# Adaptive-norm hybrid block with RWKV branch, windowed attention and squared-ReLU MLP

A Trainium2 kernel in Tile, and a series of changes to it. Each change is traced through the code, then its result is given.

The kernel normalizes and modulates a 256-row input, projects it through `w_in`, runs an RWKV branch and an attention branch, merges them through sigmoid gates and `w_out`, and ends with an MLP. Large products split operands into `F32R` high and low parts and accumulate in PSUM tiles from the pools `mm` and `ax`, four one-bank slots each. In a loop over four parts, partial sums for `k`, `r`, `v`, `q` and some gates are kept in SBUF tiles listed in `rest`. The modulation, attention and RWKV work are Python generators in `bg`, `att` and `rw`, which `pulse()` advances by rates, so their instructions are written between those of the main products. Tile derives semaphores and slot order from that written order, and the set `spilled` keeps `rwkv` from writing its loads before the matching stores.

## The inputs

The reference program's inputs, by name, type and shape:

~~~text
x: float32 [1, 256, 2048]
c: float32 [1, 2048]
w_ada: float32 [1, 2048, 12288]
b_ada: float32 [1, 12288]
norm1_gain: float32 [1, 2048]
w_in: float32 [1, 2048, 8736]
b_in: float32 [1, 8736]
rwkv_mix: float32 [1, 3360]
rwkv_w0: float32 [1, 1024]
rwkv_w2: float32 [1, 64, 1024]
rwkv_a0: float32 [1, 1024]
rwkv_a2: float32 [1, 64, 1024]
rwkv_g2: float32 [1, 160, 1024]
rwkv_k_k: float32 [1, 1024]
rwkv_k_a: float32 [1, 1024]
rwkv_r_k: float32 [1, 16, 64]
rwkv_ln_w: float32 [1, 1024]
rwkv_ln_b: float32 [1, 1024]
attn_sinks: float32 [1, 16]
w_branch_rwkv: float32 [1, 1024, 2048]
w_branch_attn: float32 [1, 1024, 2048]
w_out: float32 [1, 2048, 2048]
norm2_gain: float32 [1, 2048]
w_up: float32 [1, 2048, 8192]
w_down: float32 [1, 8192, 2048]
final_gain: float32 [2048]
~~~

## The kernel

This version passes the check below. Parts that the changes do not touch are left out, as marked.

~~~python
import math
from contextlib import ExitStack
import numpy as np
import concourse.bass as bass
import concourse.tile as tile
from concourse import mybir
from concourse._compat import with_exitstack
F32 = mybir.dt.float32
F32R = mybir.dt.float32r
AF = mybir.ActivationFunctionType
ALU = mybir.AluOpType
AX = mybir.AxisListType
PSUM = bass.MemoryType.PSUM
P = 128
T = 256
D = 2048
KC = D // P
C = 1024
FFN = 4 * D
HQ = 16
WIN = 128
L = 64
RAWB = 3
NMM = 4
NSUM = 2
NG1 = 2
RATE_BG2 = 0.5
RATE_BG = 0.7
RATE_ADA = 1.0
RATE_ATT = 1.0
RATE_RW = 1.3
WAIT16 = 3
CSPLIT = 0
ASPLIT = 0
SEQ_ATT = 0
PE_SEGS = ()
NCH = T // L
NORM_EPS = 1e-6
GN_EPS = 64e-5
KAPPA = -math.exp(-0.5)
O_R, O_K, O_V, O_WD, O_GD = 0, 1024, 2048, 3072, 3200
O_Q, O_AK, O_GR, O_GA = 3360, 4384, 4640, 6688
K_ID, K_BO, K_MT, K_B2, K_LV, K_DI, K_RS, K_ON, K_I16 = 0, 128, 256, 384, 386, 450, 834, 1094, 1222
K_N = 1478
# ... lines 45 to 71 left out
def hybrid_block(ctx: ExitStack, tc, x, c, w_ada, b_ada, norm1_gain, w_in, b_in, rwkv_mix, rwkv_w0,
                 rwkv_w2, rwkv_a0, rwkv_a2, rwkv_g2, rwkv_k_k, rwkv_k_a, rwkv_r_k, rwkv_ln_w,
                 rwkv_ln_b, attn_sinks, w_branch_rwkv, w_branch_attn, w_out, norm2_gain, w_up,
                 w_down, final_gain, consts, out):
    nc = tc.nc
    V, S, G, TE = nc.vector, nc.scalar, nc.gpsimd, nc.tensor
    const = ctx.enter_context(tc.tile_pool(name="const", bufs=1))
    wp = ctx.enter_context(tc.tile_pool(name="wp", bufs=2))
    hp = ctx.enter_context(tc.tile_pool(name="hp", bufs=1))
    mm = ctx.enter_context(tc.tile_pool(name="mm", bufs=NMM, space=PSUM))
    ax = ctx.enter_context(tc.tile_pool(name="ax", bufs=8 - NMM, space=PSUM))
    uid = [0]
    def nm(s):
        uid[0] += 1
        return f"{s}_{uid[0]}"
    def ps_mm():
        return mm.tile([P, 512], F32, tag="mm", name=nm("mm"))
    def ps_ax():
        return ax.tile([P, 512], F32, tag="ax", name=nm("ax"))
    kt = const.tile([P, K_N], F32, name="kt")
    nc.sync.dma_start(kt[:, 0:P], consts[:, 0:P])
    ident = kt[:, K_ID:K_ID + P]
    bones = kt[:, K_BO:K_BO + P]
    ones = kt[:, K_ON:K_ON + P]
    colA = const.tile([P, P], F32, name="colA")
    colB = const.tile([P, 72], F32, name="colB")
    colC = const.tile([P, 96], F32, name="colC")
    cpad = const.tile([P, KC, 32], F32, name="cpad")
    omm = const.tile([P, 27], F32, name="omm")
    bom = const.tile([P, 27], F32, name="bom")
    sc1 = const.tile([P, KC], F32, name="sc1")
    sh1 = const.tile([P, KC], F32, name="sh1")
    sc2 = const.tile([P, KC], F32, name="sc2")
    sh2 = const.tile([P, KC], F32, name="sh2")
    gtc = const.tile([P, 2 * KC], F32, name="gtc")
    kam = const.tile([P, 8], F32, name="kam")
    sinkb = const.tile([P, HQ], F32, name="sinkb")
    A_BR, A_BL, A_BQ, A_BK, A_BG, A_MX, A_ML, A_G1, A_C = 0, 24, 27, 35, 37, 69, 93, 96, 112
    B_W0, B_A0, B_KK, B_KA, B_RK, B_LW, B_LB, B_G2 = 0, 8, 16, 24, 32, 40, 48, 56
    mx_ctx = ExitStack()
    mx = mx_ctx.enter_context(tc.tile_pool(name="mx", bufs=1, reuse_waits="tile"))
    def tl(tag, shape=(T,), bufs=1, dt=F32):
        return mx.tile([P] + list(shape), dt, tag=tag, bufs=bufs, name=nm(tag))
    def ada_tile(seg, part, q):
        t = wp.tile([P, 4, 512], F32, tag="raw", bufs=RAWB, name=nm("ada"))
        nc.sync.dma_start(t[:], w_ada[q * 512:(q + 1) * 512, seg * D + part * 512:seg * D + (part + 1) * 512]
                          .rearrange("(a p) n -> p a n", p=P))
        return t
    rowA = tl("vt", (P,), 2)
    rowB = tl("bt", (P,), 2)
    rowC = tl("kt", (P,), 2)
    rowc = tl("vt", (P,), 2)
    G.memset(rowA[:], 0.0)
    G.memset(cpad[:], 0.0)
    def rows(dst, r0, src, n):
        S.dma_start(dst[r0:r0 + n, :], src.rearrange("(a b) -> a b", b=P))
    nc.sync.dma_start(rowc[0:16, :], c.rearrange("(a b) -> a b", b=P))
    ahead = [ada_tile(1, 0, q) for q in range(RAWB)]
    xt = [tl("tt", (D,), 2) for _ in range(2)]
    for tb in range(2):
        nc.sync.dma_start(xt[tb][:], x[tb * P:(tb + 1) * P, :])
    nc.sync.dma_start(kt[:, P:], consts[:, P:])
    rows(rowA, A_G1, norm1_gain, 16)
    rows(rowC, 0, b_ada, 96)
    rows(rowA, A_BR, b_in[0:3328], 26)
    S.dma_start(rowA[26:27, 0:32], b_in[3328:3360].rearrange("(a b) -> a b", a=1))
    rows(rowA, A_BQ, b_in[O_Q:O_Q + 42 * P], 42)
    rows(rowA, A_MX, rwkv_mix[0:3328], 26)
    S.dma_start(rowA[95:96, 0:32], rwkv_mix[3328:3360].rearrange("(a b) -> a b", a=1))
    for r0, src, n in ((B_W0, rwkv_w0, 8), (B_A0, rwkv_a0, 8), (B_KK, rwkv_k_k, 8),
                       (B_KA, rwkv_k_a, 8), (B_RK, rwkv_r_k, 8), (B_LW, rwkv_ln_w, 8),
                       (B_LB, rwkv_ln_b, 8), (B_G2, norm2_gain, 16)):
        rows(rowB, r0, src, n)
    S.dma_start(sinkb[:], attn_sinks.rearrange("(a b) -> a b", a=1).broadcast_to([P, HQ]))
    pc = ps_ax()
    TE.transpose(pc[:, 0:KC], rowc[0:KC, :], kt[0:KC, K_ID:K_ID + KC])
    S.activation(cpad[:, :, 0], pc[:, 0:KC], AF.Sigmoid)
    V.tensor_tensor(cpad[:, :, 0], cpad[:, :, 0], pc[:, 0:KC], op=ALU.mult)
    for row, colt, n in ((rowA, colA, P), (rowC, colC, 96), (rowB, colB, 72)):
        pa = ps_ax()
        TE.transpose(pa[:, 0:n], row[0:n, :], kt[0:n, K_ID:K_ID + n])
        V.tensor_copy(colt[:], pa[:, 0:n])
    V.tensor_scalar(kam[:], colB[:, B_KA:B_KA + 8], -1.0, 1.0, op0=ALU.mult, op1=ALU.add)
    V.tensor_scalar(omm[:], colA[:, A_MX:A_MX + 27], -1.0, 1.0, op0=ALU.mult, op1=ALU.add)
    V.tensor_tensor(bom[:], omm[:], colA[:, 0:27], op=ALU.mult)
    def ada_sum(acc, n, dst, c0, seg, gain):
        ps = ps_ax()
        for j in range(n):
            TE.matmul(ps[:, j:j + 1], lhsT=acc[:, j * P:(j + 1) * P], rhs=ones[:, 0:1], start=True, stop=True)
        o = dst[:, c0:c0 + n]
        V.tensor_tensor(o, ps[:, 0:n], colC[:, seg * KC + c0:seg * KC + c0 + n], op=ALU.add)
        if gain is not None:
            V.scalar_tensor_tensor(o, in0=o, scalar=1.0, in1=gain[:, c0:c0 + n], op0=ALU.add, op1=ALU.mult)
    def ada_pe(seg, part, dst, gain):
        pg = ps_ax()
        for q in range(4):
            t = ahead.pop(0) if ahead else ada_tile(seg, part, q)
            for a in range(4):
                TE.matmul(pg[32 * a:32 * a + 32, :], lhsT=cpad[:, 4 * q + a, :], rhs=t[:, a, :],
                          start=(q == 0), stop=(q == 3))
            yield
        acc = wp.tile([P, 512], F32, tag="acc", bufs=2, name=nm("acc"))
        S.copy(acc[:], pg[:])
        ada_sum(acc, 4, dst, 4 * part, seg, gain)
    def ada_dve(seg, part, dst, gain):
        acc = wp.tile([P, 512], F32, tag="acc", bufs=2, name=nm("acc"))
        for q in range(4):
            t = ada_tile(seg, part, q)
            for a in range(4):
                ck = cpad[:, 4 * q + a, 0:1]
                if q == 0 and a == 0:
                    V.tensor_scalar(acc[:], t[:, a, :], ck, None, op0=ALU.mult)
                else:
                    V.scalar_tensor_tensor(acc[:], in0=t[:, a, :], scalar=ck, in1=acc[:],
                                           op0=ALU.mult, op1=ALU.add)
            yield
        ada_sum(acc, 4, dst, 4 * part, seg, gain)
    def ada_vec(seg, dst, gain=None):
        for part in range(4):
            yield from (ada_pe if seg in PE_SEGS else ada_dve)(seg, part, dst, gain)
    def drain(g):
        for _ in g:
            pass
    def rows_of(dst, wide, cols):
        V.tensor_copy(wide[:], cols.unsqueeze(2).broadcast_to([P, KC, P]))
        for j in range(4):
            ps = ps_ax()
            for i in range(4):
                TE.matmul(ps[:, i * P:(i + 1) * P], lhsT=wide[:, 4 * j + i, :], rhs=ident, start=True, stop=True)
            S.copy(dst[:, j * 512:(j + 1) * 512], ps[:])
# ... lines 202 to 204 left out
    def advance(queue):
        while queue:
            try:
                next(queue[0])
                return
            except StopIteration:
                queue.pop(0)
    def pulse():
        for n, queue in (("bg", bg), ("att", att), ("rw", rw)):
            owed[n] += rate[n]
            while owed[n] >= 1.0:
                owed[n] -= 1.0
                advance(queue)
    def finish(queue):
        while queue:
            advance(queue)
    def split(raw, n, width):
        step = max(1, 1024 // width)
        for a in range(0, n, step):
            m = min(step, n - a)
            hi = wp.tile([P, m, width], F32R, tag="whi", bufs=4, name=nm("whi"))
            lo = wp.tile([P, m, width], F32R, tag="wlo", bufs=4, name=nm("wlo"))
            S.copy(hi[:], raw[:, a:a + m, :])
            V.tensor_tensor(lo[:], raw[:, a:a + m, :], hi[:].bitcast(F32), op=ALU.subtract)
            yield a, m, hi, lo
    def feed(w, k0, nk, cols, blocks, xh, xl, begin, end):
        width = sum(m for _, _, m in blocks)
        raw = wp.tile([P, nk, width], F32, tag="raw", bufs=RAWB, name=nm("raw"))
# ... lines 233 to 247 left out
    def cols_product(w, kblocks, c0, widths, xh, xl):
        ps = ps_mm()
        for k0 in range(0, kblocks, 8):
            feed(w, k0, 8, [(c0, sum(widths))], [(ps, j, m) for j, m in enumerate(widths)], xh, xl, 0, kblocks - 1)
        return ps
    def rows_product(w, kb0, kblocks, c0, uh, ul):
        pss = [ps_mm(), ps_ax()]
        wv = w.rearrange("(kc p) n -> p kc n", p=P)
        for k0 in range(0, kblocks, 4):
            raw = wp.tile([P, 4, 512], F32, tag="raw", bufs=RAWB, name=nm("raw"))
# ... lines 258 to 269 left out
    sq = hp.tile([P, 8, T], F32, tag="hA0", name="sq")[:].rearrange("p a b -> p (a b)")
    xn_ = [tl("ar", (4, T), 2) for _ in range(2)] + [tl(n, (2, T), 2) for n in ("vt", "bt") for _ in range(2)]
    def xnT(k, n=1):
        t, o = (xn_[k // 4], k % 4) if k < 8 else (xn_[2 + (k - 8) // 2], k % 2)
        return t[:, o:o + n, :].rearrange("p a b -> p (a b)")
    def rstd_of(dst, ss, n, eps):
        V.tensor_scalar(dst, ss, 1.0 / n, eps, op0=ALU.mult, op1=ALU.add)
        S.activation(dst, dst, AF.Sqrt)
        V.reciprocal(dst, dst)
    for tb in range(2):
        S.activation(sq, xt[tb][:], AF.Square, accum_out=st_s[:, tb:tb + 1])
    rstd_of(st_s[:, 2:4], st_s[:, 0:2], D, NORM_EPS)
    S.activation(xt[0][:], xt[0][:], AF.Copy, scale=st_s[:, 2:3])
    V.tensor_scalar(xt[1][:], xt[1][:], st_s[:, 3:4], None, op0=ALU.mult)
    for k2 in range(KC // 2):
        ps = ps_ax()
        for i in range(2):
            for tb in range(2):
# ... lines 288 to 290 left out
    def halves(what):
        ts = [[hp.tile([P, 8, T], F32R, tag=f"{n}{i}", name=nm(what)) for i in range(2)] for n in ("hA", "hB")]
        return [(lambda k, t=t: t[k // 8][:, k % 8, :]) for t in ts]
    hA, hB = halves("h")
    def flat(t, g=0):
        return t[:, 2 * g:2 * g + 2, :].rearrange("p a b -> p (a b)")
    def modulated(part):
        gemv = ada_pe if part == 0 else ada_dve
        yield from gemv(1, part, sc1, colA[:, A_G1:A_G1 + KC])
        yield from gemv(0, part, sh1, None)
        for k in range(4 * part, 4 * part + 4):
            t = xnT(k)
            V.tensor_scalar(t, t, sc1[:, k:k + 1], sh1[:, k:k + 1], op0=ALU.mult, op1=ALU.add)
            S.copy(hA(k), t)
            V.tensor_tensor(hB(k), t, hA(k).bitcast(F32), op=ALU.subtract)
    e_l, e_k, e_r, e_v, e_kv, e_q = [ps_mm() for _ in range(NMM)] + [ps_ax() for _ in range(6 - NMM)]
    kept = ((e_l, O_WD, e_kv, O_AK), (e_k, O_K, e_r, O_R), (e_v, O_V, e_q, O_Q))
    q8 = const.tile([P, 8], F32, name="q8")
    V.tensor_scalar(q8[:], colA[:, A_BQ:A_BQ + 8], 0.125, None, op0=ALU.mult)
    grd = tc.dram_tile([16, P, 2 * T], F32, name="grd")
    qd = tc.dram_tile([4, P, 2 * T], F32, name="qd")
    rkvd = tc.dram_tile([6, P, 2 * T], F32, name="rkvd")
    sums = [(("k", 1), O_K + 256), (("r", 1), O_R + 256), (("v", 1), O_V + 256)] + \
           [(("q", i), O_Q + 256 * i) for i in range(1, 4)] + [(("g", g), O_GR + 256 * g) for g in range(NSUM)]
    t_s1 = tl("p4", (4, T), 2)
    t_s2 = tl("p4", (4, T), 2)
    rest = [(t, i) for t in [tl("tt", (8, T), 2) for _ in range(2)] for i in range(4)]
    rest = [(t_s1, 0), (t_s1, 1), (t_s2, 0), (t_s2, 1)] + rest
    def shifted(dst, ps, m, j):
        mix, om = colA[0:m, A_MX + j:A_MX + j + 1], omm[0:m, j:j + 1]
        S.activation(dst[:, 1:T], ps[:, 1:T], AF.Identity, bias=colA[0:m, j:j + 1], scale=om)
        S.activation(dst[:, 0:1], ps[:, 0:1], AF.Identity, bias=bom[0:m, j:j + 1], scale=om)
        V.scalar_tensor_tensor(dst[:, 1:T], in0=ps[:, 0:T - 1], scalar=mix, in1=dst[:, 1:T],
                               op0=ALU.mult, op1=ALU.add)
    tw = mx.tile([P, T], F32, name="tw")
    sgd = mx.tile([P, T], F32, name="sgd")
    sgd2 = mx.tile([32, T], F32, name="sgd2")
    HS = [slice(0, L), slice(L, 2 * L)]
    sbd = [[[mx.tile([P, P], F32, name=nm("sbd")) for _ in range(2)] for i in range(2)] for j in range(2)]
# ... lines 330 to 333 left out
    def c4(t):
        return t.rearrange("p (c t) -> p c t", c=NCH)
    def chunk(c):
        return slice(c * L, (c + 1) * L)
    def zipped(gens):
        gens = list(gens)
        while gens:
            for g in list(gens):
                try:
                    next(g)
                except StopIteration:
                    gens.remove(g)
            yield
    yrd = tc.dram_tile([4, P, T], F32, name="yrd")
    yr, spilled = {}, set()
    A_RKV = (("k", 8), ("r", 0), ("v", 16))
    def prep(ss, st, scr):
        j = ss % 2
        st["g4"] = g4 = tl("g4", (2, 8), 2)
        st["ar"] = ar = tl("ar", (2, NCH, 2, L), 2)
        st["tok"] = tok = {n: tl(n, (2, 2, P), 2) for n in ("vt", "bt", "kt")}
        st["bv"] = bv = tl("bv", (2, T), 2)
        for i in range(2):
            b = 2 * ss + i
            kT, rT, vT = [st["in"][:, n, i, :] for n in range(3)]
            p4 = tl("p4", (4 * T + NCH,), 2)
            aT, eN, kk = [p4[:, o * T:(o + 1) * T] for o in range(3)]
            eP = p4[:, 3 * T:].rearrange("p (c t) -> p c t", c=NCH)
            def col(o):
                return colB[:, o + b:o + b + 1]
            lw = tl("lw", (P,), 2)
            cl = slice(b * P, (b + 1) * P)
            nc.sync.dma_start(lw[0:L, :], rwkv_w2[:, cl])
            nc.sync.dma_start(lw[L:P, :], rwkv_a2[:, cl])
            p1 = ps_ax()
            TE.matmul(p1[:, 0:T], lhsT=lw[0:L, :], rhs=tw[0:L, :], start=True, stop=True)
            p2 = ps_ax()
            TE.matmul(p2[:, 0:T], lhsT=lw[L:P, :], rhs=tw[L:P, :], start=True, stop=True)
            G.memset(eP[:, :, 0:1], 0.0)
            S.activation(eP[:, :, 1:], c4(p1[:, 0:T]), AF.Sigmoid, bias=col(B_W0), scale=1.0)
            S.activation(aT, p2[:, 0:T], AF.Sigmoid, bias=col(B_A0), scale=1.0)
            yield
            S.activation(kk, kT, AF.Square, scale=col(B_KK))
            pn = ps_ax()
            for tb in range(2):
                TE.matmul(pn[:, 2 * tb:2 * tb + 2], lhsT=kk[:, tb * P:(tb + 1) * P], rhs=kt[:, K_B2:K_B2 + 2],
                          start=True, stop=True)
            rn = tl("rn", (4,), 2)
            V.tensor_scalar(rn[:], pn[:, 0:4], 1e-24, None, op0=ALU.max)
            S.activation(rn[:], rn[:], AF.Sqrt)
            V.reciprocal(rn[:], rn[:])
            rx = tl("yn", (4, L), 2)
            S.copy(rx[:], rn[:].unsqueeze(2).broadcast_to([P, 4, L]))
            cs = tl("cs", (NCH, L + 1), 2)
            V.tensor_tensor_scan(cs[:].rearrange("p c t -> p (c t)"), data0=kt[:, K_RS:K_RS + NCH * (L + 1)],
                                 data1=p4[:, 3 * T:], initial=0.0,
                                 op0=ALU.mult, op1=ALU.add)
            gi = g4[:, i, :]
            V.tensor_copy(gi[:, 0:NCH], cs[:, :, 32])
            V.tensor_tensor(cs[:], cs[:], gi[:, 0:NCH].unsqueeze(2).broadcast_to([P, NCH, L + 1]), op=ALU.subtract)
            S.activation(eP, cs[:], AF.Exp, scale=KAPPA)
            S.activation(c4(eN), cs[:, :, 1:], AF.Exp, scale=-KAPPA)
            V.tensor_tensor(gi[:, 4:7], cs[:, 0:3, L], gi[:, 1:4], op=ALU.add)
            S.activation(gi[:, 4:7], gi[:, 4:7], AF.Exp, scale=KAPPA)
            yield
            pn = ps_ax()
            for tb in range(2):
                TE.matmul(pn[:, tb * P:(tb + 1) * P],
                          lhsT=rx[:, 2 * tb:2 * tb + 2, :].rearrange("p a b -> p (a b)"), rhs=ident,
                          start=True, stop=True)
            V.scalar_tensor_tensor(kk, in0=kT, scalar=col(B_KK), in1=pn[:, 0:T], op0=ALU.mult, op1=ALU.mult)
            km = tl("km", (T,), 2)
            S.activation(km[:], aT, AF.Identity, bias=kam[:, b:b + 1], scale=col(B_KA))
            V.tensor_tensor(km[:], km[:], kT, op=ALU.mult)
            V.tensor_tensor(ar[:, i, :, 0, :], c4(kk), eP[:, :, 0:L], op=ALU.mult)
            bn = tl("cs", (T,), 2)
            V.scalar_tensor_tensor(bn[:], in0=kk, scalar=-1.0, in1=aT, op0=ALU.mult, op1=ALU.mult)
            V.tensor_tensor(bn[:], bn[:], eN, op=ALU.mult)
            ke = eN
            V.tensor_tensor(ke, km[:], eN, op=ALU.mult)
            V.tensor_tensor(ar[:, i, :, 1, :], c4(rT), eP[:, :, 1:], op=ALU.mult)
            V.scalar_tensor_tensor(km[:], in0=rT, scalar=col(B_RK), in1=km[:], op0=ALU.mult, op1=ALU.mult)
            yield
            while "sums" not in spilled:
                print("wait sums")
                yield
            if i == 0:
                st["tt"] = tt = tl("tt", (8, 2, P), 2)
            mt = kt[:, K_MT:K_MT + P].rearrange("p (o n) -> p o n", o=1).broadcast_to([P, NCH, P])
            for h in range(2):
                pT = ps_ax()
                for c in range(NCH):
                    cp, p = c // 2, c % 2
                    a2 = ar[HS[h], i, c].rearrange("p a b -> p (a b)")
                    for ty, src in ((0, bn[:]), (1, ke)):
                        o = (cp * 2 + ty) * P
                        TE.matmul(pT[HS[p], o:o + P], lhsT=src[HS[h], chunk(c)], rhs=a2, start=True, stop=True)
                u0 = 4 * i + 2 * h
                V.tensor_tensor(tt[:, u0:u0 + 2].rearrange("p u y n -> p (u y) n"),
                                pT[:].rearrange("p (c n) -> p c n", c=NCH), mt, op=ALU.mult)
            for p in range(2):
                nc.sync.dma_start(scr[j, p, 4 * i:4 * i + 4].rearrange("u s t -> s u t"),
                                  tt[HS[p], 4 * i:4 * i + 4, 0, 0:L])
            yield
            pbn = ps_ax()
            TE.matmul(pbn[:, 0:T], lhsT=bones, rhs=km[:], start=True, stop=True)
            V.tensor_tensor(bv[:, i, :], vT, pbn[:, 0:T], op=ALU.mult)
            for n, (src, dst) in enumerate(((bn[:], "bt"), (ke, "kt"), (vT, "vt"))):
                if n == 1:
                    pbn = ps_ax()
                o = (n + 1) % 2 * T
                for cp in range(2):
                    TE.transpose(pbn[:, o + cp * P:o + (cp + 1) * P], src[:, cp * P:(cp + 1) * P], ident)
                S.copy(tok[dst][:, i].rearrange("p a b -> p (a b)"), pbn[:, o:o + T])
            yield
    def inverse16(scr, dds):
# ... lines 450 to 458 left out
        tmp = tl("rs", (L,), 4)
        G.tensor_copy(x16[:, 0].rearrange("p a b -> p (a b)"), kt[:, K_I16:K_I16 + 256])
        yield
        for s in range(15):
            n, m = 15 - s, s + 1
            t_ = tmp[:, 0:n * m].rearrange("p (n m) -> p n m", m=m)
            G.tensor_tensor(t_, a16[:, s, m:16].unsqueeze(2).broadcast_to([P, n, m]),
                            x16[:, 0, s:s + 1, 0:m].broadcast_to([P, n, m]), op=ALU.mult)
            G.tensor_tensor(x16[:, 0, m:16, 0:m], x16[:, 0, m:16, 0:m], t_, op=ALU.add)
        G.tensor_copy(x16[:, 1], x16[:, 0].rearrange("p a b -> p b a"))
        scr2 = tc.dram_tile([2, 4, 2, 16, 256], F32, name=nm("scr2"))
# ... lines 470 to 480 left out
    def levels(st, dd):
        tt = st["tt"]
        W = dd[:, 8:12].rearrange("p a x n -> p (a x) n")
# ... lines 484 to 516 left out
    def chain(j, st, dd):
# ... lines 518 to 520 left out
        for c in range(NCH):
            cp, p = c // 2, c % 2
            R = HS[p]
# ... lines 524 to 576 left out
            yield
    def norm(ss, st):
        y = st["y"][:].rearrange("p i c n -> p i (c n)")
        for i in range(2):
            b = 2 * ss + i
# ... lines 582 to 586 left out
            rd = tl("rd", (NCH,), 2)
            V.tensor_scalar(rd[:], mv[:, :, 1], GN_EPS, None, op0=ALU.add)
            S.activation(rd[:], rd[:], AF.Sqrt)
            V.reciprocal(rd[:], rd[:])
# ... lines 591 to 597 left out
            yield
            pF = ps_ax()
            for cp in range(2):
                TE.transpose(pF[:, cp * P:(cp + 1) * P], y[:, i, cp * P:(cp + 1) * P], ident)
            TE.matmul(pF[:, T:], lhsT=lg[:, 0, :], rhs=sgd[:], start=True, stop=False)
            TE.matmul(pF[:, T:], lhsT=lg[0:32, 1, :], rhs=sgd2[:], start=False, stop=True)
            yo = tl("yn", (T,), 2)
            S.activation(yo[:], pF[:, 0:T], AF.Identity, bias=colB[:, B_LB + b:B_LB + b + 1],
                         scale=colB[:, B_LW + b:B_LW + b + 1])
            V.tensor_tensor(yo[:], yo[:], st["bv"][:, i, :], op=ALU.add)
            V.tensor_tensor(yo[:], yo[:], pF[:, T:], op=ALU.mult)
            if ss < 2:
                nc.sync.dma_start(yrd[b], yo[:])
            else:
                split_y(b, yo[:])
            yield
    def split_y(b, yo):
        S.copy(yr["hi"][:, b, :], yo)
        V.tensor_tensor(yr["lo"][:, b, :], yo, yr["hi"][:, b, :].bitcast(F32), op=ALU.subtract)
    def rwkv(in0, in1):
        inp, last = [in0, in1], []
        for ss in (0, 2):
            if ss:
                while len(spilled) < 7:
                    print("wait")
                    yield
                inp = [tl("in", (3, 2, T), 2) for _ in range(2)]
                for j in range(2):
                    for n in range(3):
                        nc.sync.dma_start(inp[j][:, n].rearrange("p a b -> p (a b)"), rkvd[3 * j + n])
            sts = [{"in": inp[j]} for j in range(2)]
            yield from zipped(last)
            scr = tc.dram_tile([2, 2, 8, L, L], F32, name=nm("scr"))
            yield from zipped(prep(ss + j, sts[j], scr) for j in range(2))
            dds = [tl("in", (12, 2, L), 2) for _ in range(2)]
            yield from inverse16(scr, dds)
            yield from zipped(levels(sts[j], dds[j]) for j in range(2))
            yield from zipped(chain(j, sts[j], dds[j]) for j in range(2))
            last = [norm(ss + j, sts[j]) for j in range(2)]
        yr["hi"] = tl("tt", (8, T), 2, F32R)
        yr["lo"] = tl("tt", (8, T), 2, F32R)
        y0 = tl("ar", (4, T), 2)
        nc.sync.dma_start(y0[:], yrd[:].rearrange("b p t -> p b t"))
# ... lines 641 to 644 left out
    kd = mx.tile([P, 2, T], F32, name="kd")
    vtok = mx.tile([P, 2, P], F32, name="vtok")
    yad = tc.dram_tile([8, P, T], F32, name="yad")
    def attention(qb, qT):
# ... lines 649 to 651 left out
        for hh in range(2):
            hs = slice(hh * L, (hh + 1) * L)
            ps = ps_ax()
            TE.matmul(ps[:, 0:P], lhsT=qT[hs, 0:P], rhs=kd[hs, kv, 0:P], start=True, stop=True)
            TE.matmul(ps[:, P:W3], lhsT=qT[hs, P:T], rhs=kd[hs, kv, :], start=True, stop=True)
            V.scalar_tensor_tensor(sT[:, hh, :], in0=kt[:, K_DI:K_DI + W3],
                                   scalar=-(2.0 ** (-(2 * qb + hh + 1) / 2.0)), in1=ps[:, 0:W3],
                                   op0=ALU.mult, op1=ALU.add)
        yield
        V.tensor_reduce(m[:, 0:2], sT[:, :, 0:P], axis=AX.X, op=ALU.max)
        V.tensor_reduce(m[:, 2:4], sT[:, :, P:W3], axis=AX.X, op=ALU.max)
        sk = sinkb[:, 2 * qb:2 * qb + 2].rearrange("p (o h) -> p o h", o=1).broadcast_to([P, 2, 2])
        def m2(i):
            return m[:, 4 * i:4 * i + 4].rearrange("p (o h) -> p o h", o=2)
# ... lines 666 to 704 left out
    def pair(q2, qT=None):
        if qT is None:
            qT = tl("qa", (2, T), 2)
            nc.sync.dma_start(flat(qT), qd[q2])
        two = [attention(2 * q2 + i, qT[:, i]) for i in range(2)]
        if SEQ_ATT:
            for g in two:
                yield from g
        else:
            yield from zipped(two)
# ... lines 715 to 745 left out
    drain(modulated(0))
    def gate_out(g, t, src):
        for i in range(2):
            bc = A_BG + 2 * g + i
            S.activation(t[:, i, :], src[:, i * T:(i + 1) * T], AF.Sigmoid, bias=colA[:, bc:bc + 1], scale=1.0)
        nc.sync.dma_start(grd[g], flat(t))
    for part in range(4):
        k0 = 4 * part
        if part < 3:
            bg.append(modulated(part + 1))
            rate["bg"] = RATE_ADA
        for p0, c0, p1, c1 in kept:
            feed(w_in, k0, 4, [(c0, 256), (c1, 256)], [(p, j, P) for p in (p0, p1) for j in range(2)],
                 hA, hB, 0, KC - 1)
        for g2 in range(0, len(sums), 2):
            two = sums[g2:g2 + 2]
            ps = [ps_ax() for _ in two]
            feed(w_in, k0, 4, [(c, 256) for _, c in two], [(p, j, P) for p in ps for j in range(2)],
                 hA, hB, k0, k0 + 3)
            for a, ((what, n), _) in enumerate(two):
                t, j = rest[g2 + a]
                o = flat(t, j)
                if part == 0:
                    S.copy(o, ps[a][:])
                else:
                    V.tensor_tensor(o, ps[a][:], o, op=ALU.add)
                if part == 3:
                    t = t[:, 2 * j:2 * j + 2, :]
                    if what == "g":
                        gate_out(n, t, o)
                    elif what == "q":
                        for j in range(2):
                            S.activation(t[:, j, :], t[:, j, :], AF.Identity, bias=q8[:, 2 * n + j:2 * n + j + 1],
                                         scale=0.125)
                        nc.sync.dma_start(qd[n], o)
            if part == 3 and g2 == 2:
                finish(bg)
                begin_heads()
                begin_attention()
                rate["rw"], rate["att"] = RATE_RW, RATE_ATT
        finish(bg)
    bg.append(ada_vec(2, gtc[:, 0:KC]))
    bg.append(ada_vec(4, sc2, colB[:, B_G2:B_G2 + KC]))
    bg.append(ada_vec(3, sh2))
    mad = tc.dram_tile([8, P, 2 * T], F32, name="mad")
    def gates(g):
        ps = cols_product(w_in, KC, O_GR + g * 256, [P, P], hA, hB)
        gate_out(g, tl("gr", (2, T), 3), ps)
    def keyed(ss):
        for n, (_, a_b) in enumerate(A_RKV):
            ps = cols_product(w_in, KC, (O_K, O_R, O_V)[n] + ss * 256, [P, P], hA, hB)
            t = tl("gr", (2, T), 3)
            for i in range(2):
                shifted(t[:, i, :], ps[:, i * T:(i + 1) * T], P, a_b + 2 * ss + i)
            nc.sync.dma_start(rkvd[3 * (ss - 2) + n], flat(t))
            spilled.add((ss, n))
    spilled.add("sums")
    rate["bg"] = RATE_BG
    left = list(range(NSUM, 16))
    for g in left[:NG1]:
        gates(g)
    keyed(2)
    keyed(3)
    ps = cols_product(w_in, KC, O_WD + 256, [32], hA, hB)
    shifted(sgd2, ps[0:32, 0:T], 32, 26)
    S.activation(sgd2[:], sgd2[:], AF.Sigmoid)
    for g in left[NG1:]:
        gates(g)
    print("att left", len(att))
    finish(att)
    yh, yl = halves("ya")
    for q2 in range(4):
        t = tl("qa", (2, T), 2)
        nc.sync.dma_start(t[:], yad[2 * q2:2 * q2 + 2].rearrange("b p t -> p b t"))
        for i in range(2):
            S.copy(yh(2 * q2 + i), t[:, i, :])
            V.tensor_tensor(yl(2 * q2 + i), t[:, i, :], yh(2 * q2 + i).bitcast(F32), op=ALU.subtract)
    for g in range(8):
        t = tl("gr", (2, T), 3)
        nc.sync.dma_start(flat(t), grd[8 + g])
        ps = cols_product(w_branch_attn, 8, g * 256, [P, P], yh, yl)
        V.tensor_tensor(flat(t), ps[:], flat(t), op=ALU.mult)
        nc.sync.dma_start(mad[g], flat(t))
    rate["bg"] = RATE_BG2
    print("rw left", len(rw))
    finish(rw)
    mhi, mlo = halves("m")
    yh, yl = [(lambda k, t=t: t[:, k, :]) for t in (yr["hi"], yr["lo"])]
    for g in range(8):
        t = tl("gr", (2, T), 3)
        nc.sync.dma_start(flat(t), grd[g])
        ma = tl("sT", (2, T), 2)
        nc.sync.dma_start(flat(ma), mad[g])
        ps = cols_product(w_branch_rwkv, 8, g * 256, [P, P], yh, yl)
        o = flat(t)
        V.tensor_tensor(o, ps[:], o, op=ALU.mult)
        V.tensor_tensor(o, o, flat(ma), op=ALU.add)
        for i in range(2):
            k = 2 * g + i
            S.copy(mhi(k), t[:, i, :])
            V.tensor_tensor(mlo(k), t[:, i, :], mhi(k).bitcast(F32), op=ALU.subtract)
    mx_ctx.close()
    ml = ctx.enter_context(tc.tile_pool(name="ml", bufs=1, reuse_waits="tile"))
    x1 = ml.tile([P, 2, D], F32, name="x1")
    for tb in range(2):
        nc.sync.dma_start(x1[:, tb, :], x[tb * P:(tb + 1) * P, :])
    acc = ml.tile([P, 2, D], F32, name="accd")
    x1T = ml.tile([P, KC, T], F32, tag="ug", bufs=2, name="x1T")
    wide = ml.tile([P, KC, P], F32, tag="fg", name="wide1")
    gt1 = ml.tile([P, D], F32, tag="gt", name="gt1")
    rows_of(gt1, wide, gtc[:, 0:KC])
    ss2 = ml.tile([P, 16], F32, name="ss2")
    for cg in range(4):
        pss = rows_product(w_out, 0, KC, cg * 512, mhi, mlo)
        print('bg left', len(bg)) if cg == 3 else None
        cs_ = slice(cg * 512, (cg + 1) * 512)
        for tb in range(2):
            t = ml.tile([P, 512], F32, tag="tt", bufs=2, name=nm("tt"))
            V.tensor_tensor(t[:], pss[tb][:], gt1[:, cs_], op=ALU.mult)
            V.tensor_tensor(x1[:, tb, cs_], x1[:, tb, cs_], t[:], op=ALU.add)
            S.activation(t[:], x1[:, tb, cs_], AF.Square, accum_out=ss2[:, tb * 4 + cg:tb * 4 + cg + 1])
        for k2 in range(2):
            ps = ps_ax()
            for i in range(2):
                k = cg * 4 + k2 * 2 + i
# ... lines 871 to 874 left out
    finish(bg)
    V.tensor_reduce(ss2[:, 8:10], ss2[:, 0:8].rearrange("p (a b) -> p a b", a=2), axis=AX.X, op=ALU.add)
    rstd_of(ss2[:, 10:12], ss2[:, 8:10], D, NORM_EPS)
    rb = ml.tile([P, 2, P], F32, name="rb")
    S.copy(rb[:], ss2[:, 10:12].unsqueeze(2).broadcast_to([P, 2, P]))
    ps = ps_ax()
    for tb in range(2):
        TE.matmul(ps[:, tb * P:(tb + 1) * P], lhsT=rb[:, tb, :], rhs=ident, start=True, stop=True)
    rbc = ml.tile([P, T], F32, name="rbc")
    S.copy(rbc[:], ps[:, 0:T])
# ... lines 885 to 893 left out
    NG = 8
    def up(g):
        u = ml.tile([P, 2, 8, T], F32R, tag="ug", bufs=2, name=nm("u"))
        for c2 in range(4):
            ps = cols_product(w_up, KC, g * 1024 + c2 * 256, [P, P], hA, hB)
            t = ml.tile([P, 512], F32, tag="tt", bufs=2, name=nm("tt"))
            uh = u[:, 0, 2 * c2:2 * c2 + 2, :].rearrange("p a b -> p (a b)")
            ul = u[:, 1, 2 * c2:2 * c2 + 2, :].rearrange("p a b -> p (a b)")
            S.activation(t[:], ps[:], AF.Relu)
            V.tensor_tensor(t[:], t[:], t[:], op=ALU.mult)
            S.copy(uh, t[:])
            V.tensor_tensor(ul, t[:], uh.bitcast(F32), op=ALU.subtract)
        return u
    def down(g, u):
        for cg in range(4):
            cs_ = slice(cg * 512, (cg + 1) * 512)
            pss = rows_product(w_down, g * 8, 8, cg * 512, *[(lambda k, a=a: u[:, a, k, :]) for a in range(2)])
            for tb in range(2):
# ... lines 912 to 915 left out
                if g == NG - 1:
# ... lines 917 to 919 left out
                    t = ml.tile([P, 512], F32, tag="tt", bufs=2, name=nm("tt"))
# ... lines 921 to 923 left out
    for g in range(NG):
        nxt = up(g + 1) if g + 1 < NG else None
        if g == NG - 2:
            finish(bg)
            wide = ml.tile([P, KC, P], F32, tag="fg", name="wide2")
            gt2 = ml.tile([P, D], F32, tag="gt", name="gt2")
            rows_of(gt2, wide, gtc[:, KC:])
            fg = ml.tile([P, D], F32, tag="fg", name="fg")
# ... lines 932 to 944 left out
_INS = ['x', 'c', 'w_ada', 'b_ada', 'norm1_gain', 'w_in', 'b_in', 'rwkv_mix', 'rwkv_w0', 'rwkv_w2',
# ... lines 946 to 948 left out
def kernel(**inputs):
# ... lines 950 to 953 left out
    for name in _INS:
# ... lines 955 to 961 left out
        args.append(nc.dram_tensor(f"in_{name}_dram", a.shape, mybir.dt.from_np(a.dtype), kind="ExternalInput").ap())
    k = _constants()
    arrays["consts_dram"] = k
    args.append(nc.dram_tensor("consts_dram", k.shape, F32, kind="ExternalInput").ap())
    args.append(nc.dram_tensor("out_0_dram", (T, D), F32, kind="ExternalOutput").ap())
# ... lines 967 to 971 left out
~~~

## The check

Each version is built for the chip and then run in the instruction-level simulator with its race detector on. The run must end, and the outputs must be finite and agree with the reference within bounds. A version can fail by a data race (a PSUM bank conflict among them), a semaphore race, a deadlock, NaN or inf, wrong values, a read of memory that it has not written, or a refusal by the build. The simulator fills memory that was never written with NaN and refuses most reads of bytes that still belong to an earlier tile. Tile gives a tile its slot at its first write; tiles of one tag take their slots in the order in which the code first writes them, while other ready work may be reordered; a deadlock over slots is found when the kernel is built.

## Change 1, to the kernel above

~~~diff
--- before.py
+++ after.py
@@ -28,7 +28,7 @@
 RATE_BG = 0.7
 RATE_ADA = 1.0
 RATE_ATT = 1.0
-RATE_RW = 1.3
+RATE_RW = 1.0
 WAIT16 = 3
 CSPLIT = 0
 ASPLIT = 0
~~~

The change lowers `RATE_RW` from 1.3 to 1.0, so each `pulse()` adds less to `owed["rw"]` and the `rwkv` generator is advanced less often between the other instructions. Two things are to be checked: whether the new first-write order of tiles in shared tags such as `tt`, `in` and `p4` lets every tile get a slot, and whether the `spilled` waits in `prep` and `rwkv` end by `finish(rw)`.

`RATE_RW` enters through `rate["rw"], rate["att"] = RATE_RW, RATE_ATT`, and `pulse()` turns the rate into calls of `next(queue[0])`. It moves the moments at which `rwkv` steps, while the statements inside that generator keep their order. For `tt`, `prep` makes its request behind `while "sums" not in spilled`, and `spilled.add("sums")` stands after the part loop, so that loop's uses of `rest` come first at any rate. For `p4`, the loop's last uses of `t_s1` and `t_s2` are in part 3 at `g2` 2, and the rate line stands after both. For `in`, `dds` follows both `prep` generators and the new `inp` tiles follow `chain`, an order fixed within one generator.

The set receives "sums" once and three `(ss, n)` entries from each of `keyed(2)` and `keyed(3)`, which makes 7. All of these calls precede `finish(rw)`, so `while len(spilled) < 7` and the "sums" wait are both false by then, and a slower `rwkv` is completed there. `norm` also reads `sgd2`, which the main code writes after `keyed(3)`; at a lower rate `rwkv` is never further along at any point of the main code, so that read stays behind the write as it did before.

Verdict: it passes the check.

Result: the version passed the check.

## Change 2, on top of change 1

This one passes the check and is taken as given; a later change starts from it.

~~~diff
--- before.py
+++ after.py
@@ -618,7 +618,7 @@
         inp, last = [in0, in1], []
         for ss in (0, 2):
             if ss:
-                while len(spilled) < 7:
+                while len(spilled) < 6:
                     print("wait")
                     yield
                 inp = [tl("in", (3, 2, T), 2) for _ in range(2)]
~~~

## Change 3, on top of change 1

~~~diff
--- before.py
+++ after.py
@@ -808,7 +808,8 @@
     keyed(3)
     ps = cols_product(w_in, KC, O_WD + 256, [32], hA, hB)
     shifted(sgd2, ps[0:32, 0:T], 32, 26)
-    S.activation(sgd2[:], sgd2[:], AF.Sigmoid)
+    S.activation(sgd2[:], sgd2[:], AF.Tanh, scale=0.5)
+    V.tensor_scalar(sgd2[:], sgd2[:], 1.0, 0.5, op0=ALU.add, op1=ALU.mult)
     for g in left[NG1:]:
         gates(g)
     print("att left", len(att))
@@ -824,7 +825,7 @@
         t = tl("gr", (2, T), 3)
         nc.sync.dma_start(flat(t), grd[8 + g])
         ps = cols_product(w_branch_attn, 8, g * 256, [P, P], yh, yl)
-        V.tensor_tensor(flat(t), ps[:], flat(t), op=ALU.mult)
+        V.scalar_tensor_tensor(flat(t), in0=flat(t), scalar=1.0, in1=ps[:], op0=ALU.add, op1=ALU.mult)
         nc.sync.dma_start(mad[g], flat(t))
     rate["bg"] = RATE_BG2
     print("rw left", len(rw))
@@ -838,7 +839,7 @@
         nc.sync.dma_start(flat(ma), mad[g])
         ps = cols_product(w_branch_rwkv, 8, g * 256, [P, P], yh, yl)
         o = flat(t)
-        V.tensor_tensor(o, ps[:], o, op=ALU.mult)
+        V.scalar_tensor_tensor(o, in0=o, scalar=1.0, in1=ps[:], op0=ALU.add, op1=ALU.mult)
         V.tensor_tensor(o, o, flat(ma), op=ALU.add)
         for i in range(2):
             k = 2 * g + i
~~~

The change computes `sgd2` through `Tanh` and an affine step instead of `Sigmoid`, and adds 1.0 to the loaded gate before both branch products. Two things are to be checked: whether the values `gate_out` stores in `grd` make gate plus one, times `ps`, the intended product in both branch loops, and whether the rewritten `sgd2` equals the sigmoid of its input.

`gate_out` fills each half of its tile with `AF.Sigmoid` of `src` plus bias and stores it in `grd[g]`; the diff leaves that function alone. The attention loop loads `grd[8 + g]` and now computes (`flat(t)` + 1.0) times `ps`, where the removed line computed `ps` times the gate. The RWKV loop does the same with `grd[g]` and then adds `mad[g]`. With a stored gate s, each branch product carries 1 + s where s is intended. Since s lies between 0 and 1, the factor is more than twice too large, and three times at s = 0.5. The ratio depends on s, so no constant scale absorbs it. The sum written to `mhi` and `mlo` contains both ungated branch products as an excess.

For `sgd2`, `AF.Tanh` with `scale=0.5` gives tanh(x/2), and the `V.tensor_scalar` adds 1.0 and multiplies by 0.5. That equals the sigmoid of x, so this rewrite is right. The merged activations feed `rows_product(w_out, ...)`, and the block's output takes wrong values.

Verdict: it gives wrong values.

Result: the version gave wrong values.

~~~text
output 0 (1, 256, 2048): relative error 5.240e-01 (under 2e-2 is asked for); farthest at (0, 164, 1275): 2.457007884979248 for -38.217227935791016
~~~

## Change 4, on top of change 2

~~~diff
--- before.py
+++ after.py
@@ -351,6 +351,7 @@
         j = ss % 2
         st["g4"] = g4 = tl("g4", (2, 8), 2)
         st["ar"] = ar = tl("ar", (2, NCH, 2, L), 2)
+        st["tt"] = tt = tl("tt", (8, 2, P), 2)
         st["tok"] = tok = {n: tl(n, (2, 2, P), 2) for n in ("vt", "bt", "kt")}
         st["bv"] = bv = tl("bv", (2, T), 2)
         for i in range(2):
@@ -367,11 +368,10 @@
             nc.sync.dma_start(lw[L:P, :], rwkv_a2[:, cl])
             p1 = ps_ax()
             TE.matmul(p1[:, 0:T], lhsT=lw[0:L, :], rhs=tw[0:L, :], start=True, stop=True)
-            p2 = ps_ax()
-            TE.matmul(p2[:, 0:T], lhsT=lw[L:P, :], rhs=tw[L:P, :], start=True, stop=True)
+            TE.matmul(p1[:, T:], lhsT=lw[L:P, :], rhs=tw[L:P, :], start=True, stop=True)
             G.memset(eP[:, :, 0:1], 0.0)
             S.activation(eP[:, :, 1:], c4(p1[:, 0:T]), AF.Sigmoid, bias=col(B_W0), scale=1.0)
-            S.activation(aT, p2[:, 0:T], AF.Sigmoid, bias=col(B_A0), scale=1.0)
+            S.activation(aT, p1[:, T:], AF.Sigmoid, bias=col(B_A0), scale=1.0)
             yield
             S.activation(kk, kT, AF.Square, scale=col(B_KK))
             pn = ps_ax()
@@ -414,11 +414,6 @@
             V.tensor_tensor(ar[:, i, :, 1, :], c4(rT), eP[:, :, 1:], op=ALU.mult)
             V.scalar_tensor_tensor(km[:], in0=rT, scalar=col(B_RK), in1=km[:], op0=ALU.mult, op1=ALU.mult)
             yield
-            while "sums" not in spilled:
-                print("wait sums")
-                yield
-            if i == 0:
-                st["tt"] = tt = tl("tt", (8, 2, P), 2)
             mt = kt[:, K_MT:K_MT + P].rearrange("p (o n) -> p o n", o=1).broadcast_to([P, NCH, P])
             for h in range(2):
                 pT = ps_ax()
~~~

The change requests `prep`'s `tt` tile at its start, removes the wait for `"sums"`, and puts both low-rank matmul outputs in `p1`. Two things are to be checked: whether `prep`'s `tt` tiles can get slots while `rest` still uses its own in the two-buffer tag, and whether the wait for six `spilled` entries leaves every `rkvd` store ahead of its load.

The `tl` call takes no slot; `prep`'s tile takes one at `V.tensor_tensor(tt[:, u0:u0 + 2]...`. The part loop uses `rest[4]` to `rest[7]`, which share one `tt` tile, so the other slot is open to one `prep` tile, and the next follows the part 3 accesses. `spilled.add("sums")` remains, so the count 6 is reached with five `rkvd` stores and does not by itself order the load of `rkvd[5]`. That load belongs to `rwkv`'s second pass, after the first `prep` has used `p1`.

`p1` is `[P, 512]` in `F32`, 2 KiB per partition, exactly one PSUM bank. The first matmul takes `lw[0:L, :]`, row tile 0, and writes `p1[:, 0:T]`; the second takes `lw[L:P, :]`, row tile 64, and writes `p1[:, T:]`. Both write partitions 0 to 127. The Trainium skill's page "PSUM — Partial Sum Buffer" says different row tiles must not write one bank and quadrant together, and that at 4 or more columns this raises a collision. Here there are 256 columns each, and program order on the tensor engine places no wait between the two: a race.

Verdict: it fails with a data race.

Result: the version failed with a data race.

~~~text
PsumBankConflict: PSUM bank conflict (core 0): PE WRITE(ax_286_2289) and the earlier PE WRITE(ax_286_2289) both use PSUM bank 5, partitions 0-31, and nothing orders them: the earlier instruction is PE instruction #1407 and engine PE is only synchronized with PE instructions through #1400. PSUM collision: two Tensor Engine matmuls from different row tiles (stationary operands at SBUF partitions 0 and 64, tiling mode 64x128) write the same PSUM bank quadrant (partitions 0-127 and 0-127) without ordering. The PE array runs different row tiles of one tiling mode concurrently; on trn2 this is NRT error 1004 (PSUM_COLLISION) at 4 or more fp32 columns per matmul and silently wrong sums at 1-2 columns. Order the two with a semaphore wait, or put them on different banks. (neuron-cc's scheduler fences such pairs, in a pass concourse does not run; Tile serializes the accesses to each PSUM bank.)
[cut]
~~~
